# A change to a kernel

A Trainium2 kernel in raw Bass. Each change is traced through the code before it is run; then its result is given, and at the end why.

## The inputs

From the reference program:

~~~python
D_MODEL = 2048
BATCH = 1
SEQ = 256
DEPTH = 1
EPS = 1e-6
NSA_HEAD_DIM = 128
NSA_HEADS = D_MODEL // 256
NSA_KV_GROUPS = 2
NSA_HPG = NSA_HEADS // NSA_KV_GROUPS
NSA_WIDTH = NSA_HEADS * NSA_HEAD_DIM
NSA_KV_WIDTH = NSA_KV_GROUPS * NSA_HEAD_DIM
CMP_BLOCK = 32
CMP_STRIDE = 16
SLC_BLOCK = 64
SLC_TOPK = 16
WINDOW = 512
Q_BLOCK = 128
SEL_BIG = 1e6
RWKV_HEAD_DIM = 64
RWKV_HEADS = D_MODEL // 128
RWKV_WIDTH = RWKV_HEADS * RWKV_HEAD_DIM
W_RANK = 64
A_RANK = 64
G_RANK = 160
LNX_EPS = 64e-5
NSA_COLS = NSA_WIDTH + 6 * NSA_KV_WIDTH + 3 * NSA_HEADS
RWKV_COLS = 3 * RWKV_WIDTH + W_RANK + A_RANK + G_RANK
IN_COLS = NSA_COLS + RWKV_COLS
MIX_WIDTH = NSA_WIDTH + RWKV_WIDTH
MEM_TOKENS = 256
MEM_HEADS = 4
MEM_HEAD_DIM = D_MODEL // MEM_HEADS
N_GROUPS = 4
EXPERTS_PER_GROUP = 8
N_EXPERTS = N_GROUPS * EXPERTS_PER_GROUP
TOP_K_INNER = 2
EXPERT_FF = 256
kernel_name = "hymba_nsa_rwkv7_hiermoe_layer"
~~~

The reference program's inputs, by name, type and shape:

~~~text
x: float32 [1, 256, 2048]
mem: float32 [1, 256, 2048]
ln1_g: float32 [1, 2048]
w_in: float32 [1, 2048, 5944]
cmp_pos_k: float32 [1, 32, 128]
cmp_w1_k: float32 [1, 4096, 128]
cmp_w2_k: float32 [1, 128, 128]
cmp_pos_v: float32 [1, 32, 128]
cmp_w1_v: float32 [1, 4096, 128]
cmp_w2_v: float32 [1, 128, 128]
nsa_norm_g: float32 [1, 1024]
rwkv_mu: float32 [1, 3360]
rwkv_w0: float32 [1, 1024]
rwkv_w_up: float32 [1, 64, 1024]
rwkv_a0: float32 [1, 1024]
rwkv_a_up: float32 [1, 64, 1024]
rwkv_g_up: float32 [1, 160, 1024]
rwkv_k_k: float32 [1, 1024]
rwkv_k_a: float32 [1, 1024]
rwkv_r_k: float32 [1, 16, 64]
rwkv_lnx_g: float32 [1, 1024]
rwkv_lnx_b: float32 [1, 1024]
w_out: float32 [1, 2048, 2048]
ln_mem_g: float32 [1, 2048]
ln2_g: float32 [1, 2048]
wq_mem: float32 [1, 2048, 2048]
wk_mem: float32 [1, 2048, 2048]
wv_mem: float32 [1, 2048, 2048]
wo_mem: float32 [1, 2048, 2048]
ln3_g: float32 [1, 2048]
router_group_w: float32 [1, 2048, 4]
router_group_b: float32 [1, 4]
router_expert_w: float32 [1, 2048, 32]
router_expert_b: float32 [1, 32]
moe_w_gate: float32 [1, 32, 2048, 256]
moe_w_up: float32 [1, 32, 2048, 256]
moe_w_down: float32 [1, 32, 256, 2048]
lnf_g: float32 [2048]
~~~

## The kernel

This version passes the check below. Parts that the changes do not touch are left out, as marked.

~~~python
from contextlib import ExitStack
import concourse.bass as bass
from concourse import mybir
F32 = mybir.dt.float32
F32R = mybir.dt.float32r
I32 = mybir.dt.int32
ALU = mybir.AluOpType
ACT = mybir.ActivationFunctionType
AX = mybir.AxisListType
P = 128
T, D = 256, 2048
NT = T // P
NC = D // P
# ... lines 14 to 20 left out
CH = 64
NCH = T // CH
HEADS = (slice(0, CH), slice(CH, 2 * CH))
# ... lines 24 to 26 left out
MH, MHD = 4, 512
NGR, EPG, NE, FF = 4, 8, 32, 256
# ... lines 29 to 35 stand in the diff
NPW = 5
PW = 1024
BIG = -1e30
class Progress:
    def __init__(self, sem, steps):
        self.sem, self.steps, self.n = sem, list(steps), 0
        self.value = {k: i + 1 for i, k in enumerate(self.steps)}
        assert len(self.value) == len(self.steps)
    def at(self, key):
        return self.sem, self.value[key]
    def mark(self, key):
        assert self.steps[self.n] == key, (self.steps[self.n], key)
        self.n += 1
        return self.sem, 1
def decoder_layer(nc, x_in, mem, ln1_g, w_in, cmp_pos_k, cmp_w1_k, cmp_w2_k, cmp_pos_v, cmp_w1_v,
# ... lines 51 to 55 left out
    with ctx:
        def sem(name):
            return ctx.enter_context(nc.semaphore(name))
        ARENA = 52992
# ... lines 60 to 63 left out
        def over(name, at, *dims, dtype=F32R):
            return nc.alloc_sbuf_tensor_at(name, [P, *dims], dtype, offset=arena_base + 4 * at)
# ... lines 66 to 69 left out
            def take(self, *dims):
                n = 1
                for d in dims:
                    n *= d
                assert self.at + n <= self.end, (self.at, n, self.end)
                k = int(self.at >= FIXED)
                assert k or self.at + n <= FIXED
                v = arenas[k][:, self.at - k * FIXED:self.at + n - k * FIXED]
                self.at += n
                if len(dims) == 1:
                    return v
                names = "abcde"[:len(dims)]
                kw = {c: d for c, d in zip(names[1:], dims[1:])}
                return v.rearrange(f"p ({' '.join(names)}) -> p {' '.join(names)}", **kw)
        UN = NC * UC
        fixed = Region(0, FIXED)
        ring = fixed.take(RING, UN)
        hT_at = fixed.at
        hT = fixed.take(NC, T)
        concat_at = fixed.at
        concatT = fixed.take(NC, T)
        ident = fixed.take(P)
# ... lines 92 to 100 left out
        warm = fixed.take(2)
# ... lines 102 to 110 left out
        masks = r1.take(9, CH)
# ... lines 112 to 145 left out
        r1.at = piece_at[4] + 2 * PW
# ... lines 147 to 158 left out
        keep2 = r2.at
# ... lines 160 to 174 left out
        sums = r2.take(2, 4)
# ... lines 176 to 183 left out
        square_junk = over("square_junk", start + NC // 2 * T, NT, D, dtype=mybir.dt.bfloat16)
        assert start + NC * T <= nsa_end
        x = r3.take(NT, D)
        x_end = r3.at
# ... lines 188 to 191 left out
        oT = concatT
        qmT = over("memory_queries", start, NC, T, dtype=F32)
# ... lines 194 to 214 stand in the diff
        tTs = r5.take(2, P)
        G = over("slot_onehots", r5.at, NT, 4 * CAP, dtype=F32)
        r5.take(NT, 4 * CAP)
        Gt = over("scatter_onehots", entries_end, 2, NT, P)
        G_all = over("entry_onehots", entries_end, NT, 2 * T)
        slot_weight, half_factor, factor2 = r5.take(2), r5.take(2), r5.take(2)
# ... lines 221 to 226 left out
        def unit_of(p, kind, e):
            if kind == 2:
                return 6 * p + (6 if p < NPAIR - 1 else 4) + e
            return 6 * p - (2 if p else 0) + (4 if p and kind else 2 * kind) + e
        assert sorted(unit_of(p, k, e) for p in range(NPAIR) for k in range(3) for e in range(2)) == list(range(6 * NPAIR))
# ... lines 232 to 256 stand in the diff
        def slot(s):
            return ring[:, s, :]
# ... lines 259 to 266 left out
        bank = [ctx.enter_context(nc.psum_tensor(f"bank{i}", [P, 512], F32)) for i in range(8)]
# ... lines 268 to 302 left out
        index = {k: n for n, k in enumerate(keys)}
        LOOPS = (("wout", w_out[0]), ("wq", wq_mem[0]), ("wo", wo_mem[0]))
        NLU = D // UC
# ... lines 306 to 320 left out
        class Chain:
            def __init__(self, eng, s):
                self.eng, self.s, self.n = eng, s, 0
            def __call__(self, ins):
                self.n += 1
                ins.then_inc(self.s, 1)
                self.eng.wait_ge(self.s, self.n)
        TOKMAJOR = ("vs", "vw", "mv")
        act_proj = Progress(sem("act_projection_copied"), keys)
        pool_c = Progress(sem("pool_constants"), ["warm", "clear", "ident", "masks", "nsa", "moe"])
        pe_c = Progress(sem("pe_params"), ["prm", "gates"])
        dve_c = Progress(sem("dve_params"), ["prm", "mixm", "gds", "gates"])
        act_c = Progress(sem("act_params"), ["tm"])
        LV = range(1, 6)
        pe_rw = Progress(sem("pe_rwkv"), [
# ... lines 336 to 342 left out
        act_rw = Progress(sem("act_rwkv"), [
# ... lines 344 to 347 left out
        dve_rw = Progress(sem("dve_rwkv"), [
# ... lines 349 to 355 left out
        pool_rw = Progress(sem("pool_rwkv"), [
# ... lines 357 to 359 left out
        SUMMED = {"na": 16, "n2": 24, "n3": 32, "nf": 40}
        squared = sem("act_squared")
        NORMS = ("n1", "nm", "na", "n2", "n3")
        fills = {k: (4 if k == "na" else 8) for k in NORMS}
        act_n = Progress(sem("act_norm"), [k for n in NORMS + ("nf",) for k in ([("n1", q, tt) for tt in range(NT) for q in ("sq", "sqrt")]
                                               if n == "n1" else ([] if n in SUMMED else [(n, "sq")]) + [(n, "sqrt")])])
        dve_n = Progress(sem("dve_norm"), [k for n in NORMS for k in
# ... lines 367 to 373 left out
        act_h1 = Progress(sem("tokens_hi"), range(8))
        act_mh = Progress(sem("mem_hi"), range(8))
        dve_ml = Progress(sem("mem_lo"), range(8))
        pe_n = Progress(sem("pe_norm"), [(n, f) for n in NORMS for f in range(fills[n])])
        HT = [(h, tt) for h in range(NH) for tt in range(NT)]
        NHT = len(HT)
        pe_a = Progress(sem("pe_nsa"), ["h", "sum", "kv"] + [
# ... lines 381 to 383 left out
        dve_a = Progress(sem("dve_nsa"), ["cube", "gelu", "kcmp"] + [
            k for i in range(NHT) for k in (("m", i), ("p", i))])
        act_a = Progress(sem("act_nsa"), ["hcw", "hc", "th"] + [
# ... lines 387 to 389 left out
        pool_a = Progress(sem("pool_nsa"), ["blk"])
# ... lines 391 to 396 left out
        PAIRS = NLU // 2
        WC = 2 * UC
# ... lines 399 to 407 left out
        pe_m = Progress(sem("pe_mem"), [k for w, h in MEM_ORDER
                                        for k in ([(w, h, 0), (w, h, 1)] if w == "s" else [(w, h)])])
        dve_m = Progress(sem("dve_mem"), [k for h in range(MH) for k in
                                          [("m", h, 0), ("m", h, 1), ("p", h, 0), ("p", h, 1)]])
        act_m = Progress(sem("act_mem"), [k for w, h in MEM_ORDER
# ... lines 413 to 416 left out
            return bank[4 + 3 * (h % 2)]
# ... lines 418 to 424 stand in the diff
        onehot_g = sem("moe_slot_onehot")
        pe_hs, act_hs, dve_hs = sem("moe_gathered"), sem("moe_gathered_odd"), sem("moe_gathered_even")
        act_pair, dve_pair, pool_pair = sem("moe_first_pair_odd"), sem("moe_first_pair_even"), sem("moe_pair_copied")
# ... lines 428 to 432 left out
        over_full, over_done = sem("round_weights_full"), sem("round_pair_done")
# ... lines 434 to 488 left out
        def flat(ap):
            return ap.rearrange("p a b -> p (a b)")
        block = ctx.enter_context(nc.Block())
        @block.sync
        def _(sp):
# ... lines 494 to 505 left out
            sp.wait_ge(*pool_c.at("clear"))
# ... lines 507 to 547 left out
            def load_unit(expert, kind, i, full):
                if kind < 2:
                    for gu, src in enumerate((moe_w_gate, moe_w_up)):
                        w = src[0, bass.ds(expert, 1)].rearrange("e (p c) n -> p (e c) n", p=P)
                        sp.dma_start(gate_up_unit(i)[:, gu], w[:, kind * (NC // 2):kind * (NC // 2) + NC // 2, :])\
                            .then_inc(full, 16)
                else:
                    w = moe_w_down[0, bass.ds(expert, 1)].rearrange("e (c p) n -> p (e c) n", p=P)
                    for f in range(2):
                        sp.dma_start(down_unit(i)[:, f, :], w[:, f, :]).then_inc(full, 16)
# ... lines 558 to 560 left out
            for n, (_, w) in enumerate(LOOPS):
# ... lines 562 to 571 left out
                if n == 2:
# ... lines 573 to 575 left out
                    sp.dma_start(lnp, ln3_g[0].rearrange("(p c) -> p c", p=P)).then_inc(s_late, 16)
                    sp.dma_start(rw[:, :, 0:NGR], router_group_w[0].rearrange("(c p) n -> p c n", p=P)).then_inc(s_late, 16)
                    sp.dma_start(rw[:, :, NGR:], router_expert_w[0].rearrange("(c p) n -> p c n", p=P)).then_inc(s_late, 16)
                    sp.dma_start(rb[:, 0:NGR], router_group_b[0].partition_broadcast(P)).then_inc(s_late, 16)
                    sp.dma_start(rb[:, NGR:], router_expert_b[0].partition_broadcast(P)).then_inc(s_late, 16)
# ... lines 581 to 589 left out
            def pair_free(p, kind):
                u = unit_of(p, kind, 0)
                for e in range(2):
                    before = u + e - NSLOT
                    for q in range(NPAIR):
                        for k in range(3):
                            if before in (unit_of(q, k, 0), unit_of(q, k, 1)):
                                sp.wait_ge(*((pe_dq, 4 * q + 4) if k == 2 else (pe_gu, 2 * q + k + 1)))
# ... lines 598 to 603 left out
            load_expert(0, 1, 1)
            load_expert(1, 0, 0)
# ... lines 606 to 612 stand in the diff
                pair_free(p, 0)
# ... lines 614 to 620 stand in the diff
            with sp.If(nov > 0):
                with sp.Fori(0, ROUNDS - 1) as r:
                    with sp.Fori(0, NPAIR) as j:
                        v = r * NPAIR + j
# ... lines 625 to 631 stand in the diff
                sp.wait_ge(*dve_n.at(("nf", "out", f)))
                sp.dma_start(out[0, tt * P:tt * P + P, cs], x[:, tt, cs]).then_inc(s_out, 16)
            sp.wait_ge(s_out, 128)
        @block.tensor
        def _(pe):
# ... lines 637 to 639 left out
            def product(k):
# ... lines 641 to 662 left out
                if key[0] in TOKMAJOR:
                    if r == 0:
                        pe.matmul(b2(n % 2, 4), zer, bc(zer.unsqueeze(1), 4, P), start=True, stop=False)
                    half = k % 8 // 4
# ... lines 667 to 670 left out
                else:
                    half, c = divmod(r, NC)
# ... lines 673 to 701 left out
            for f in range(8):
# ... lines 703 to 705 left out
                if f == 1:
                    pe.wait_ge(s_prm, 16 * 18)
                    pe.wait_ge(*pool_c.at("ident"))
                    pe.transpose(bank[2][:, 0:P], tA[:, 0, 0:P], ident)
                    pe.transpose(bank[2][:, P:2 * P], tB[:, 0, 0:P], ident).then_inc(*pe_c.mark("prm"))
# ... lines 711 to 1060 left out
            for what, h in MEM_ORDER:
                if what == "s":
                    memory_scores(h)
                elif what == "t":
                    memory_transposes(h)
                else:
                    memory_values(h)
            looped_tokens(2, normed, (SRC_MEM + MH // 2, SRC_MEM + MH))
# ... lines 1069 to 1075 stand in the diff
                if f in (3, 5, 7):
                    logits(2 * f - 6)
# ... lines 1078 to 1090 stand in the diff
                for t in range(NT):
                    pe.matmul(at, ones, upto[:, t, :], start=t == 0, stop=False)
                if tt == 0:
                    pe.matmul(at, minus, routed[:, 1, :], start=False, stop=False)
                mm = pe.matmul(at, not_before, routed[:, tt, :], start=False, stop=True)
            mm.then_inc(*pe_r.mark("pos"))
            for src, at in ((routed, 0), (upto, 64)):
# ... lines 1098 to 1104 stand in the diff
                for tt in range(NT):
                    for part in range(2):
                        mm = pe.matmul(bank[gather_bank(c)][:, :], h3[:, c, part, tt, :], G_all[:, tt, :],
                                       start=tt + part == 0, stop=tt + part == 2)
                mm.then_inc(pe_hs, 1)
# ... lines 1110 to 1116 left out
            def pair_slots(p):
                if p == 0:
                    pe.wait_ge(*dve_r.at("weights"))
                if p % 2 == 0:
                    pe.wait_ge(onehot_g, p // 2 + 1)
                if p == 1:
                    pe.wait_ge(dve_gt, 1)
# ... lines 1124 to 1133 stand in the diff
                half = q // 2
                def place(e):
                    return unit_of(p, half, e) % NSLOT
                if q % 2 == 0:
                    for e in range(2):
                        pe.wait_ge(unit_full[place(e)], 32 * (unit_of(p, half, e) // NSLOT + 1))
# ... lines 1140 to 1149 stand in the diff
                for j in range(2):
                    mm = pe.transpose(bank[b][:, j * P:j * P + P], hid[:, j * P:j * P + P], ident)
                return mm
            def down_quarter(q, i):
                for f in range(2):
                    for e in range(2):
                        o = slice(e * CAP, e * CAP + CAP)
                        mm = pe.matmul(bank[4 + q][o, :], tTs[:, f, o], down_unit(i(e))[:, f, q * 512:q * 512 + 512],
                                       start=f == 0, stop=f == 1)
                return mm
# ... lines 1160 to 1162 left out
            def down(p):
                pe.wait_ge(act_tT, p + 1)
                for e in range(2):
                    u = unit_of(p, 2, e)
                    pe.wait_ge(unit_full[u % NSLOT], 32 * (u // NSLOT + 1))
                if p:
                    pe.wait_ge(dve_sc, 8 * p)
                for q in range(4):
                    down_quarter(q, lambda e: unit_of(p, 2, e) % NSLOT).then_inc(pe_dq, 1)
# ... lines 1172 to 1176 left out
            def scatter(p, q):
                for f in (2 * q, 2 * q + 1):
# ... lines 1179 to 1181 left out
                        pe.wait_ge(dve_sc, 8 * p + f - 3)
                    elif f < 2:
# ... lines 1184 to 1190 stand in the diff
                if p:
                    pair_slots(p)
                    hidden_transposes(p - 1)
# ... lines 1194 to 1199 stand in the diff
                    scatter(p - 1, 1)
                else:
# ... lines 1202 to 1211 left out
            with pe.If(nov > 0):
                with pe.Fori(0, ROUNDS - 1) as r:
                    with pe.Fori(0, NPAIR) as j:
                        v = r * NPAIR + j
                        pe.wait_ge(over_g, v * 2 + 2)
                        slots(0, lambda tt: round_weights[:, tt, :], 1, 0, 1, 2 * P).then_inc(over_gt, 1)
# ... lines 1218 to 1230 stand in the diff
                                pe.wait_ge(over_lo, v * 4 + f // 2 + 1)
                            if f >= 2:
# ... lines 1233 to 1235 left out
        def _(act):
            act_self_ = Chain(act, act_self)
            A = nc.scalar.activation
            def root(name):
                act.wait_ge(*dve_n.at((name, "var")))
                A(rms_s, rms_r, ACT.Sqrt).then_inc(*act_n.mark((name, "sqrt")))
# ... lines 1242 to 1274 left out
            act.wait_ge(*pool_c.at("warm"))
            ready(ACT.Sqrt, 0)
            for tt in range(NT):
# ... lines 1278 to 1281 left out
                A(rms_s[:, tt:tt + 1], rms_r[:, tt:tt + 1], ACT.Sqrt).then_inc(*act_n.mark(("n1", "sqrt", tt)))
# ... lines 1283 to 1292 left out
            def piece_rounded(p):
# ... lines 1294 to 1302 left out
                nc.scalar.copy(piece_half(p, 0), raw_piece(p)).then_inc(piece_hi, 1)
# ... lines 1304 to 1317 left out
            act.wait_ge(*pool_c.at("masks"))
# ... lines 1319 to 1323 left out
            A(gds[0:32, 1, :], z[0:32, 3, :], ACT.Tanh, scale=0.5).then_inc(*act_c.mark("tm"))
            for n in range(2, FIRST):
                gap()
            for g in range(NGRP):
# ... lines 1328 to 1364 left out
                for c in range(NCH):
                    act.wait_ge(*pe_rw.at(("Z", g, c)))
                    nc.scalar.copy(flat(Zs), bank[2][:, 0:P]).then_inc(*act_rw.mark(("Zs", g, c)))
# ... lines 1368 to 1372 left out
                nc.scalar.copy(flat(tA), bank[7][:, :]).then_inc(*act_rw.mark(("ys", g)))
# ... lines 1374 to 1376 left out
                A(small_v, small_v, ACT.Sqrt).then_inc(*act_rw.mark(("sq2", g)))
# ... lines 1378 to 1406 left out
            nc.scalar.copy(flat(hc), bank[2][:, P:P + 64]).then_inc(*act_a.mark("hc"))
# ... lines 1408 to 1418 left out
            for i in range(NHT + 2):
# ... lines 1420 to 1435 left out
                if 0 < i <= NHT:
# ... lines 1437 to 1443 left out
                    nc.scalar.copy(t_[0:NCMP, 4, :], bank[6][0:NCMP, 0:P]).then_inc(*act_a.mark(("t", i - 1)))
# ... lines 1445 to 1447 left out
                if i > 1:
                    h, tt = HT[i - 2]
                    act.wait_ge(*pe_a.at(("o", i - 2)))
                    nc.scalar.copy(ya[:, tt, h * P:h * P + P], bank[7][:, 0:P]).then_inc(*act_a.mark(("o", i - 2)))
                    act.wait_ge(*act_a.at(("o", i - 2)))
                    if i > 2:
                        act.wait_ge(squared, i - 2)
                    A(junk, ya[:, tt, h * P:h * P + P], ACT.Square, accum_out=rms_p[:, tt, h:h + 1])\
                        .then_inc(squared, 1)
                    gap2()
            def loop_half(s, h):
                nc.scalar.copy(lspl[2 * s + h][:, 0, :], slot(s)[:, h * HU:h * HU + HU]).then_inc(loop_hi, 1)
# ... lines 1460 to 1462 left out
                    loop_half(s, h)
# ... lines 1464 to 1470 stand in the diff
                    if out_copy or weights:
                        act.wait_ge(pe_loop, 2 * i + n * NLU + s + 1)
                    if out_copy:
                        for half in range(2):
                            ins = nc.scalar.copy(qmT[:, bass.ds(4 * i + 2 * s + half, 1), :],
# ... lines 1476 to 1493 left out
            def tokens_hi(i):
                for tt in range(NT):
                    ins = A(h3_part(0, tt, i), x_part(tt, i), ACT.Copy)
                ins.then_inc(*act_r.mark(("h3hi", i)))
# ... lines 1498 to 1507 left out
            for f in range(8):
                normed_hi("n2", f, c_ln2, lambda c: over_concat[:, c, :]).then_inc(src_hi, 1)
# ... lines 1510 to 1514 left out
            act.wait_ge(*dve_n.at(("n2", "factor")))
            for what, h in MEM_ORDER:
# ... lines 1517 to 1523 left out
                elif what == "t":
# ... lines 1525 to 1527 left out
                    nc.scalar.copy(flat(mpT[:, h % 2]), turned_bank(h)[:, :]).then_inc(*act_m.mark(("t", h)))
# ... lines 1529 to 1539 left out
            loop_stream(2, last=True)
            tokens_hi(PAIRS - 1)
            root("n3")
            ready(ACT.Exp, 3)
            act.wait_ge(*pe_r.at("flat"))
            nc.scalar.copy(lgT[0:36, :], bank[2][0:36, 0:T]).then_inc(*act_r.mark("flat"))
            act.wait_ge(*dve_r.at("gd"))
            A(ge, gd_, ACT.Exp).then_inc(*act_r.mark("ge"))
            act.wait_ge(*dve_r.at("m2"))
            A(e2, m2, ACT.Exp).then_inc(*act_r.mark("e2"))
            def gathered(q, first):
                for c in (4 * q + 1, 4 * q + 3):
                    act.wait_ge(pe_hs, c + 1)
                    A(hs[:, c, :], bank[gather_bank(c)][:, :], ACT.Copy, scale=lnp[:, c:c + 1]).then_inc(act_hs, 1)
# ... lines 1554 to 1560 stand in the diff
            def hidden(b):
                return nc.scalar.copy(tTs[:, :, :], b2(b, 4)[:, 0:2, :])
            def down_hi(q):
                return nc.scalar.copy(osp[q % 2][:, 0, :], bank[4 + q][:, :])
# ... lines 1565 to 1567 left out
            def down(p, q):
                act.wait_ge(pe_dq, 4 * p + q + 1)
# ... lines 1570 to 1572 left out
            act.wait_ge(*dve_r.at("base"))
            first = [act.value_load(base_i[0:1, e:e + 1], min_val=0, max_val=2 * T - CAP) for e in range(2)]
            for q in range(4):
                gathered(q, first)
            act.wait_ge(*dve_r.at("ovi"))
            nov = act.value_load(count_i[0:1, 0:1], min_val=0, max_val=1)
            for p in range(NPAIR):
# ... lines 1580 to 1584 left out
                act.wait_ge(pe_gu, 2 * p + 2)
# ... lines 1586 to 1590 left out
            with act.If(nov > 0):
# ... lines 1592 to 1605 left out
                act.wait_ge(over_done, (ROUNDS - 1) * NPAIR + 1)
                A(warmed[:, 0:2], warm, ACT.Sqrt)
            for f in range(8):
                q, tt = divmod(f, 2)
                act.wait_ge(dve_sc, 8 * (NPAIR - 1) + f + 1)
                A(final_junk[:, f, :], x[:, tt, q * 512:q * 512 + 512], ACT.Square,
                  accum_out=rms_p[:, tt, q:q + 1]).then_inc(squared, 1)
            root("nf")
        @block.vector
        def _(dve):
            link = Chain(dve, dve_self)
            V = nc.vector
            def rms_var(name, n):
                if name in SUMMED:
                    dve.wait_ge(squared, SUMMED[name])
# ... lines 1621 to 1649 left out
            dve.wait_ge(*pool_c.at("ident"))
            for tt in range(NT):
                r_, s_ = rms_r[:, tt:tt + 1], rms_s[:, tt:tt + 1]
                dve.wait_ge(*act_n.at(("n1", "sq", tt)))
                V.tensor_scalar(r_, s_, 1.0 / D, EPS, ALU.mult, ALU.add).then_inc(*dve_n.mark(("n1", "var", tt)))
# ... lines 1655 to 1734 left out
                V.tensor_tensor(tA, tD, tA, ALU.subtract).then_inc(*dve_rw.mark(("D", g)))
# ... lines 1736 to 1910 left out
            def tokens_lo(i):
                dve.wait_ge(*act_r.at(("h3hi", i)))
# ... lines 1913 to 1915 left out
            def loop_stream(n, residual=True, last=False):
                def step(i, s, weights):
                    if residual and s == 1:
                        for tt in range(NT):
                            if tt == 0:
                                dve.wait_ge(pe_first, i + PAIRS * (n // 2) + 1)
# ... lines 1922 to 1948 left out
            V.tensor_scalar(query_factor, rms_r, MHD ** -0.5, None, ALU.mult).then_inc(*dve_n.mark(("n2", "factor")))
            dve.wait_ge(*dve_n.at(("n2", "factor")))
# ... lines 1951 to 1979 left out
            for f in range(8):
                normed_out("n3", f, c_ln3)
                if f == 1:
                    rms_var("n3", D)
                if f == 3:
                    rms_factor("n3").then_inc(*dve_n.mark(("n3", "factor")))
# ... lines 1986 to 1991 stand in the diff
            def first_only(dst, eq, w):
# ... lines 1993 to 2001 left out
            TT(gd_, lg[:, :, 0:NGR], bc(rmax.unsqueeze(2), 2, NGR), ALU.subtract).then_inc(*dve_r.mark("gd"))
            dve.wait_ge(*dve_r.at("gd"))
# ... lines 2004 to 2006 left out
            TT(goh, goh, bc(rtop.unsqueeze(2), 2, NGR), ALU.is_equal).then_inc(*dve_r.mark("goh"))
            dve.wait_ge(*dve_r.at("goh"))
# ... lines 2009 to 2017 left out
            V.tensor_reduce(m2, d8, AX.X, ALU.max).then_inc(*dve_r.mark("m2"))
            dve.wait_ge(*dve_r.at("m2"))
# ... lines 2020 to 2026 left out
            V.tensor_tensor_scan(flat(upto), flat(by_tile), flat(routed), 0.0, ALU.mult, ALU.add)\
                .then_inc(*dve_r.mark("routed"))
            dve.wait_ge(*pe_r.at("pos"))
# ... lines 2030 to 2040 left out
            ins.then_inc(*dve_r.mark("all"))
# ... lines 2042 to 2047 left out
            dve.wait_ge(*pe_r.at("cnt"))
# ... lines 2049 to 2051 left out
            V.tensor_copy(base_i, base).then_inc(*dve_r.mark("base"))
            slot_numbers().then_inc(*dve_r.mark("posm"))
            link(V.tensor_reduce(osum[:, 0:1], bank[0][:, 0:NE], AX.X, ALU.max))
            link(V.tensor_scalar(osum[:, 1:2], osum[:, 0:1], float(CAP), None, ALU.is_gt))
            V.tensor_copy(count_i[:, 0:1], osum[:, 1:2]).then_inc(*dve_r.mark("ovi"))
            def expert_weights():
                dve.wait_ge(*act_r.at("ge"))
                link(V.tensor_reduce(pg, ge, AX.X, ALU.add))
                link(V.reciprocal(pg, pg))
                link(TT(pg, pg, factor2, ALU.mult))
                dve.wait_ge(*act_r.at("e2"))
                link(V.tensor_scalar(w1_, e2, 1.0, None, ALU.add))
                link(V.reciprocal(w1_, w1_))
                link(TT(w1_, w1_, pg, ALU.mult))
                link(TT(w2_, w1_, e2, ALU.mult))
                link(V.tensor_scalar(w1_, w1_, 0.5, None, ALU.mult))
                link(V.tensor_scalar(w2_, w2_, 0.5, None, ALU.mult))
                link(TT(c8, o1, bc(w1_.unsqueeze(2), 2, EPG), ALU.mult))
                link(TT(eq8, o2, bc(w2_.unsqueeze(2), 2, EPG), ALU.mult))
                link(TT(c8, c8, eq8, ALU.add))
                V.tensor_copy(comb[:, :, :, 0], bc(rms_r.unsqueeze(2), 2, NPAIR))
                for t in range(NT):
                    for e in range(2):
# ... lines 2075 to 2083 stand in the diff
                    dve.wait_ge(pe_hs, c + 1)
# ... lines 2085 to 2091 stand in the diff
                for e in range(2):
                    o = slice(e * CAP, e * CAP + CAP)
# ... lines 2094 to 2119 left out
                added(scatter_bank(f), f).then_inc(dve_sc, 1)
            dve.wait_ge(*dve_r.at("base"))
# ... lines 2122 to 2128 stand in the diff
                    down(p - 1, 0)
                    down(p - 1, 1)
# ... lines 2131 to 2146 left out
            with dve.If(nov > 0):
                V.tensor_copy(osum[:, 0:1], osum[:, 1:2]).then_inc(over_done, 1)
                with dve.Fori(0, ROUNDS - 1) as r:
                    V.tensor_scalar(edge, edge, float(CAP), None, ALU.add).then_inc(over_base, 1)
# ... lines 2151 to 2154 left out
                    TT(late_entry, entry, bc(edge.unsqueeze(1), 2, NE), ALU.is_gt).then_inc(over_base, 1)
                    dve.wait_ge(over_base, r * 5 + 3)
                    TT(posm, entry, bc(base.unsqueeze(1), 2, NE), ALU.subtract).then_inc(over_base, 1)
                    dve.wait_ge(over_base, r * 5 + 4)
                    TT(posm, posm, late_entry, ALU.mult).then_inc(over_base, 1)
                    with dve.Fori(0, NPAIR) as j:
# ... lines 2161 to 2163 left out
                        V.tensor_copy(round_weights, comb[:, :, bass.ds(j, 1), :].rearrange("p t o c -> p t (o c)"))
                        V.tensor_copy(round_pos, posm[:, :, bass.ds(j * 2, 2)]).then_inc(over_g, 1)
                        dve.wait_ge(over_g, v * 2 + 1)
                        for tt in range(NT):
# ... lines 2168 to 2175 stand in the diff
                        dve.wait_ge(over_th, v + 1)
                        hidden_1(0).then_inc(over_h1, 1)
# ... lines 2178 to 2196 left out
        def _(pool):
            link = Chain(pool, pool_self)
            G_ = nc.gpsimd
            def select(ap, op, base, pattern, ch, fill=0.0):
                return G_.affine_select(out=ap, in_=ap, compare_op=op, fill=fill, base=base, pattern=pattern,
                                        channel_multiplier=ch)
            G_.memset(warm, 0.0).then_inc(*pool_c.mark("warm"))
            G_.memset(tA[:, 0, 0:P], 0.0)
            G_.memset(tB[:, 0, 0:P], 0.0).then_inc(*pool_c.mark("clear"))
            link(G_.memset(ident, 0.0))
            link(select(ident, ALU.not_equal, 0, [[-1, P]], 1, fill=1.0))
            G_.memset(zraw, 0.0).then_inc(*pool_c.mark("ident"))
# ... lines 2209 to 2242 left out
            G_.tensor_copy(maskc[:, 0, 15:16], maskc[:, 0, 15:16]).then_inc(*pool_c.mark("masks"))
# ... lines 2244 to 2271 left out
            for tt in range(NT):
                link(G_.memset(biasw[:, tt, :], 0.0))
                link(select(biasw[:, tt, :], ALU.is_ge, tt * P, [[-1, T]], 1, fill=BIG))
            G_.tensor_copy(biasw[:, 0, 0:1], biasw[:, 0, 0:1]).then_inc(*pool_c.mark("nsa"))
            pool.wait_ge(pe_loop, NLT)
            iota = G_.iota
            link(iota(ioti[:, 0:8], [[-1, 8]], base=8, channel_multiplier=0))
            link(G_.tensor_copy(wtie, ioti[:, 0:8]))
            G_.memset(ones, 1.0)
            G_.memset(minus, -1.0)
            link(G_.memset(not_before, -1.0))
            link(select(not_before, ALU.is_ge, 0, [[-1, P]], 1))
            link(G_.memset(by_tile, 1.0))
# ... lines 2285 to 2304 stand in the diff
                        ins = G_.tensor_scalar(G[:, tt, e * CAP:e * CAP + CAP], iota_r, posm[:, tt, 4 * k + e:4 * k + e + 1],
                                               None, ALU.is_equal)
                ins.then_inc(onehot_g, 1)
# ... lines 2308 to 2313 stand in the diff
        "rwkv_k_a", "rwkv_r_k", "rwkv_lnx_g", "rwkv_lnx_b", "w_out", "ln_mem_g", "ln2_g", "wq_mem", "wk_mem",
        "wv_mem", "wo_mem", "ln3_g", "router_group_w", "router_group_b", "router_expert_w", "router_expert_b",
        "moe_w_gate", "moe_w_up", "moe_w_down", "lnf_g"]
_OUTS = [((1, T, D), "float32")]
# ... lines 2318 to 2328 left out
    for i, (shape, dtype) in enumerate(_OUTS):
# ... lines 2330 to 2335 left out
~~~

## The check

Each version is built for the chip and then run in the instruction-level simulator with its race detector on. The run must end, and the outputs must be finite and agree with the reference within bounds. A version can fail by a data race, a semaphore race, a deadlock, NaN or inf, wrong values, a read of memory that it has not written, or a refusal by the build. The simulator fills memory that was never written with NaN and refuses most reads of bytes that still belong to an earlier tile. The race detector takes semaphore waits and drains, with what follows from them, as order. Queue order serves between TensorE's matmuls and transposes, except in the row-tile case below; on another engine it does not order a compute instruction's write after an earlier compute instruction's read, whatever the distance. It also counts as data races, when nothing orders them, two engines on one PSUM bank and 32-partition quadrant, reads included; two matmuls from different row tiles of one tiling mode into one bank and quadrant; and two Pool instructions in which different Q7 cores both read or both write the same 16 partitions, the cores being counted from each operand's start partition. A wait on an engine's compute instruction covers its earlier compute instructions. Most reads of SBUF or PSUM bytes last written under another tensor's name are refused, padding included.

## Change 1, to the kernel above

~~~diff
--- before.py
+++ after.py
@@ -29,7 +29,7 @@
 CAP = 64
 NPAIR, NQUAD = NE // 2, NE // 4
 ROUNDS = T // CAP
-NSLOT = 7
+NSLOT = 8
 UC = 256
 RING = 4
 NPB = 6
@@ -194,21 +194,25 @@
         HU = UN // 2
         entries_end = start + NC * 2 * T
         assert entries_end + NT * 2 * T <= keep2 - UN
-        units_at = (keep2 - UN, 0, UN, 2 * UN, 3 * UN, concat_at, ARENA - UN)
+        units_at = (keep2 - UN, 0, UN, 2 * UN, 3 * UN, concat_at, ARENA - UN, hT_at)
         expert_unit = [over(f"expert_unit{i}", at, UN, dtype=F32)[:, :] for i, at in enumerate(units_at)]
         h3 = over("h3_by_chunk", start, NC, 2, NT, P)
         hs = over("entries_by_expert", start, NC, 2 * T, dtype=F32)
-        hs_pair = over("pair_entries", hT_at, 2, NC, P, dtype=F32)
         r5 = Region(x_end, ARENA - UN)
-        rw, rb, lnp = r5.take(NC, 36), r5.take(36), r5.take(NC)
+        lnp, rb = r5.take(NC), r5.take(36)
+        hs_pair = over("pair_entries", -(-r5.at // 8) * 8, NC, P, dtype=F32)
+        rw, iota_e, not_before = r5.take(NC, 36), r5.take(2 * T), r5.take(P)
+        ones, minus, lgT = r5.take(P), r5.take(P), r5.take(T)
+        by_tile, upto, lg = r5.take(2, NE), r5.take(2, NE), r5.take(2, 36)
+        rtmp = r5.take(2, NE)
+        first_entry, last_entry, entry_sum = r5.take(2), r5.take(2), r5.take(2)
+        r5.take(-(-(x_end + NC + 36) // 8) * 8 + NC * P - r5.at)
         r5.at = -(-r5.at // 8) * 8
         def take_over(name, *dims):
             v = over(name, r5.at, *dims)
             r5.take(*dims)
             return v
-        late_square_junk = [over(f"late_square_junk{i}", at, D, dtype=mybir.dt.bfloat16)
-                            for i, at in enumerate((entries_end, r5.at))]
-        assert r5.at + D // 2 <= ARENA - 2 * UN and entries_end + D // 2 <= keep2 - UN
+        late_square_junk = over("late_square_junk", entries_end, 2, NT, 512, dtype=mybir.dt.bfloat16)
         osp = [take_over(f"down_hi_lo_{i}", 2, 512) for i in range(2)]
         hid = r5.take(FF)
         thm = r5.take(FF)
@@ -232,25 +236,18 @@
         lspl = [over(f"loop_split{i}", at, 2, HU) for i, at in
                 enumerate((2 * UN, 3 * UN, ARENA - 2 * UN, ARENA - UN))]
         over_hT, over_concat = over("act_over_hT", hT_at, NC, T), over("act_over_concat", concat_at, NC, T)
-        lnf = expert_unit[6][:, 0:D]
+        lnf = expert_unit[unit_of(NPAIR - 1, 0, 0) % NSLOT][:, 0:D]
         final_junk = over("final_square_junk", start, 8, 512, dtype=mybir.dt.bfloat16)
-        iota_e = r5.take(2 * T)
-        iota_r = iota_e[:, 0:CAP]
-        not_before, ones, minus = r5.take(P), r5.take(P), r5.take(P)
-        by_tile, upto = r5.take(2, NE), r5.take(2, NE)
-        first_entry, last_entry, entry_sum = r5.take(2), r5.take(2), r5.take(2)
+        iota_r = r5.take(CAP)
         entry, late_entry = r5.take(2, NE), r5.take(2, NE)
         edge, base = r5.take(NE), r5.take(NE)
-        lg = r5.take(2, 36)
         gd_, ge, geq, goh = (r5.take(2, NGR) for _ in range(4))
         rmax, rtop, pg, m2, e2, w1_, w2_ = (r5.take(2) for _ in range(7))
         d8, eq8, o1, o2, c8 = (r5.take(2, EPG) for _ in range(5))
-        rtmp = r5.take(2, NE)
         comb = r5.take(2, NPAIR, 3)
         routed, posm = r5.take(2, NE), r5.take(2, NE)
         wtie = r5.take(EPG)
         osum = r5.take(2)
-        lgT = r5.take(T)
         ioti = small_i[:, 0:P]
         base_i = small_i[:, P // 2:P // 2 + NE]
         count_i = ctx.enter_context(nc.sbuf_tensor("visit_counts", [P, 4], I32))
@@ -418,7 +415,7 @@
         def output_banks(h):
             return (2, 3) if h % 2 else (5, 6)
         pe_r = Progress(sem("pe_router"), ["flat", "logits", "pos", "cnt"])
-        dve_r = Progress(sem("dve_router"), ["h3lo", "gd", "goh", "m2", "routed", "all", "base", "posm", "ovi", "weights"])
+        dve_r = Progress(sem("dve_router"), ["h3lo", "flat", "gd", "goh", "m2", "routed", "all", "base", "posm", "ovi", "weights"])
         act_r = Progress(sem("act_router"), [("h3hi", i) for i in range(NLU // 2)] + ["flat", "ge", "e2"])
         unit_full = [sem(f"expert_unit{i}_full") for i in range(NSLOT)]
         pe_gu, pe_dq = sem("moe_gate_up_half"), sem("moe_down_quarter")
@@ -606,7 +603,7 @@
             sp.wait_ge(pe_loop, NLT)
             load_expert(1, 0, 1)
             load_expert(0, 2, 0)
-            sp.wait_ge(pe_gu, 1)
+            sp.wait_ge(*pe_r.at("flat"))
             load_expert(0, 2, 1)
             pair_free(1, 1)
             for p in range(2, NPAIR):
@@ -614,7 +611,7 @@
                 pair_free(p - 1, 2)
                 pair_free(p, 1)
             pair_free(NPAIR - 1, 2)
-            sp.wait_ge(pe_dq, 4 * NPAIR - 4)
+            sp.wait_ge(pe_gu, 2 * NPAIR - 1)
             sp.dma_start(lnf, lnf_g.partition_broadcast(P)).then_inc(s_late, 16)
             sp.wait_ge(*dve_r.at("ovi"))
             nov = sp.value_load(count_i[0:1, 0:1], min_val=0, max_val=1)
@@ -625,7 +622,7 @@
                         sp.wait_ge(over_done, v + 1)
                         for kind in range(3):
                             for e in range(2):
-                                load_unit(j * 2 + e, kind, 2 * kind + e, over_full)
+                                load_unit(j * 2 + e, kind, 2 * kind + e + 1, over_full)
             for f in range(8):
                 tt, q = divmod(f, 4)
                 cs = slice(q * (D // 4), q * (D // 4) + D // 4)
@@ -1069,7 +1066,8 @@
             def logits(c0):
                 pe.wait_ge(*dve_n.at(("n3", "out", c0 // 2 + 1)))
                 for c in range(c0, c0 + 4):
-                    mm = pe.matmul(bank[2][0:36, 0:T], rw[:, c, :], hT[:, c, :], start=c == 0, stop=c == NC - 1)
+                    r = c % 2 * 64
+                    mm = pe.matmul(bank[2][r:r + 36, 0:T], rw[:, c, :], hT[:, c, :], start=c < 2, stop=c >= NC - 2)
                 return mm
             for f in range(8):
                 token_transpose("n3", f, 2 * NLU, lambda i: dve_n.at(("n3", "out", i)))
@@ -1078,13 +1076,17 @@
             logits(12).then_inc(*pe_r.mark("flat"))
             def keep_busy(n):
                 for i in range(n):
-                    pe.matmul(bank[7][:, 0:T], hT[:, i, 0:P], hT[:, i, :], start=True, stop=True)
-            keep_busy(1)
+                    pe.matmul(bank[7][:, 0:T], h3[:, i, 0, 0, :], flat(h3[:, i, 0]), start=True, stop=True)
+            pe.wait_ge(*act_r.at(("h3hi", PAIRS - 1)))
+            keep_busy(4)
             pe.wait_ge(*act_r.at("flat"))
+            pe.wait_ge(*dve_r.at("flat"))
             for tt in range(NT):
-                mm = pe.transpose(bank[3][:, tt * 64:tt * 64 + 36], lgT[0:36, tt * P:tt * P + P], ident[0:36, 0:36])
+                for r in (0, 64):
+                    mm = pe.matmul(bank[3][:, tt * 64:tt * 64 + 36], lgT[r:r + 36, tt * P:tt * P + P],
+                                   ident[r:r + 36, r:r + 36], start=r == 0, stop=r == 64)
             mm.then_inc(*pe_r.mark("logits"))
-            keep_busy(10)
+            keep_busy(32)
             pe.wait_ge(*dve_r.at("routed"))
             for tt in range(NT):
                 at = bank[3][:, 64 * tt:64 * tt + NE]
@@ -1098,7 +1100,7 @@
                 for tt in range(NT):
                     mm = pe.matmul(bank[0][:, at:at + NE], ones, src[:, tt, :], start=tt == 0, stop=tt == 1)
             mm.then_inc(*pe_r.mark("cnt"))
-            keep_busy(8)
+            keep_busy(14)
             def gather(c):
                 if c >= 4:
                     pe.wait_ge(act_hs if c % 2 else dve_hs, (c - 4) // 2 + 1)
@@ -1124,10 +1126,10 @@
                 elif p:
                     pe.wait_ge(dve_sc, 8 * (p - 1))
                 slots(p % 2 * P, lambda tt: comb[:, tt, p, :], 2, 0, 3, 0).then_inc(pe_gt, 1)
-            def gate_up_chunk(b, c, k, i):
+            def gate_up_chunk(b, c, i):
                 for e in range(2):
                     o = slice(e * CAP, e * CAP + CAP)
-                    mm = pe.matmul(bank[b][o, :].rearrange("p (g n) -> p g n", g=2), hs_pair[:, k, c, o],
+                    mm = pe.matmul(bank[b][o, :].rearrange("p (g n) -> p g n", g=2), hs_pair[:, c, o],
                                    gate_up_unit(i(e))[:, :, c % (NC // 2), :], start=c == 0, stop=c == NC - 1)
                 return mm
             def gate_up(p, q):
@@ -1140,10 +1142,10 @@
                 if p == 0:
                     pe.wait_ge(act_pair, q + 1)
                     pe.wait_ge(dve_pair, q + 1)
-                else:
-                    pe.wait_ge(pool_pair, p)
+                elif q % 2 == 0:
+                    pe.wait_ge(pool_pair, 2 * p + half - 1)
                 for c in range(4 * q, 4 * q + 4):
-                    mm = gate_up_chunk(p % 2, c, p % 2, place)
+                    mm = gate_up_chunk(p % 2, c, place)
                 if q % 2:
                     mm.then_inc(pe_gu, 1)
             def hidden_turned(b):
@@ -1184,7 +1186,7 @@
                         pe.wait_ge(dve_gt, min(p + 2, NPAIR))
                     scattered(scatter_bank(f), f, q, p % 2).then_inc(pe_sc, 1)
             pe.wait_ge(*dve_r.at("all"))
-            for c in range(NC):
+            for c in range(8):
                 gather(c)
             for p in range(NPAIR):
                 gate_up(p, 0)
@@ -1194,6 +1196,9 @@
                 gate_up(p, 1)
                 if p:
                     down(p - 1)
+                else:
+                    for c in range(8, NC):
+                        gather(c)
                 gate_up(p, 2)
                 if p:
                     scatter(p - 1, 0)
@@ -1218,13 +1223,13 @@
                         pe.wait_ge(over_full, v * 192 + 192)
                         pe.wait_ge(over_copied, v + 1)
                         for c in range(NC):
-                            mm = gate_up_chunk(0, c, 0, lambda e: 2 * (c // (NC // 2)) + e)
+                            mm = gate_up_chunk(0, c, lambda e: 2 * (c // (NC // 2)) + e + 1)
                         mm.then_inc(over_gu, 1)
                         pe.wait_ge(over_hid, v + 1)
                         hidden_turned(0).then_inc(over_tr, 1)
                         pe.wait_ge(over_tT, v + 1)
                         for q in range(4):
-                            mm = down_quarter(q, lambda e: 4 + e)
+                            mm = down_quarter(q, lambda e: 5 + e)
                         mm.then_inc(over_down, 1)
                         for f in range(8):
                             if f % 2 == 0:
@@ -1464,7 +1469,9 @@
             def squares(i, n):
                 for tt in range(NT):
                     act.wait_ge(out_loop, n * NLU + tt + 3 + 2 * i)
-                    A(late_square_junk[tt][:, i * WC:i * WC + WC] if n else square_junk[:, tt, bass.ds(i * WC, WC)], x[:, tt, bass.ds(i * WC, WC)], ACT.Square,
+                    if n and i >= 2:
+                        act.wait_ge(squared, SUMMED["n2"] + NT * (i - 2) + tt + 1)
+                    A(late_square_junk[:, i % 2, tt, :] if n else square_junk[:, tt, bass.ds(i * WC, WC)], x[:, tt, bass.ds(i * WC, WC)], ACT.Square,
                       accum_out=rms_p[:, tt, bass.ds(i, 1)]).then_inc(squared, 1)
             def loop_stream(n, out_copy=False, last=False, square_last=True):
                 def step(i, s, weights):
@@ -1554,7 +1561,7 @@
                 act.wait_ge(act_hs, 2 * q + 2)
                 o = slice(4 * q + 1, 4 * q + 4, 2)
                 for e in range(2):
-                    ins = nc.scalar.copy(hs_pair[:, 0, o, e * CAP:e * CAP + CAP], hs[:, o, bass.ds(first[e], CAP)])
+                    ins = nc.scalar.copy(hs_pair[:, o, e * CAP:e * CAP + CAP], hs[:, o, bass.ds(first[e], CAP)])
                 ins.then_inc(act_pair, 1)
             def tanh(b):
                 return A(thm, bank[b][:, 0:FF], ACT.Tanh, scale=half_factor[:, b:b + 1])
@@ -1986,6 +1993,8 @@
                     dve.wait_ge(*dve_n.at(("n3", "factor")))
                     V.tensor_tensor(factor2, rms_r, rms_r, ALU.mult)
                     tokens_lo(PAIRS - 1).then_inc(*dve_r.mark("h3lo"))
+            dve.wait_ge(*pe_r.at("flat"))
+            V.tensor_copy(lgT[64:100, :], bank[2][64:100, 0:T]).then_inc(*dve_r.mark("flat"))
             dve.wait_ge(*pool_c.at("moe"))
             dve.wait_ge(*pe_r.at("logits"))
             TT = V.tensor_tensor
@@ -2075,9 +2084,9 @@
                         ins = TT(comb[:, t, :, 1 + e].rearrange("p (g j) -> p g j", g=NGR), bc(goh[:, t].unsqueeze(2), NGR, EPG // 2),
                                  bc(c8[:, t].rearrange("p (j e) -> p e j", e=2)[:, e].unsqueeze(1), NGR, EPG // 2), ALU.mult)
                 ins.then_inc(*dve_r.mark("weights"))
-            def pair_copied(k, o, first):
+            def pair_copied(o, first):
                 for e in range(2):
-                    ins = V.tensor_copy(hs_pair[:, k, o, e * CAP:e * CAP + CAP], hs[:, o, bass.ds(first[e], CAP)])
+                    ins = V.tensor_copy(hs_pair[:, o, e * CAP:e * CAP + CAP], hs[:, o, bass.ds(first[e], CAP)])
                 return ins
             def gathered(q, first):
                 for c in (4 * q, 4 * q + 2):
@@ -2085,7 +2094,7 @@
                     V.tensor_scalar(hs[:, c, :], bank[gather_bank(c)][:, :], lnp[:, c:c + 1], None, ALU.mult)\
                         .then_inc(dve_hs, 1)
                 dve.wait_ge(dve_hs, 2 * q + 2)
-                pair_copied(0, slice(4 * q, 4 * q + 3, 2), first).then_inc(dve_pair, 1)
+                pair_copied(slice(4 * q, 4 * q + 3, 2), first).then_inc(dve_pair, 1)
             def slots(turned, at, b, c0, into):
                 V.tensor_copy(Gt[:, into, :, :], bank[turned][:, at:at + 2 * P].rearrange("p (a b) -> p a b", a=2))
                 V.tensor_scalar(half_factor[:, into:into + 1], bank[b][:, c0:c0 + 1], 0.5, None, ALU.mult)
@@ -2122,7 +2131,8 @@
             first = [dve.value_load(base_i[0:1, e:e + 1], min_val=0, max_val=2 * T - CAP) for e in range(2)]
             for q in range(4):
                 gathered(q, first)
-            expert_weights()
+                if q == 1:
+                    expert_weights()
             for p in range(NPAIR):
                 pair_slots(p)
                 if p:
@@ -2168,8 +2178,8 @@
                             ins = TT(G[:, tt, 0:P].rearrange("p (e s) -> p e s", s=CAP), bc(iota_r.unsqueeze(1), 2, CAP),
                                      bc(round_pos[:, tt, :].unsqueeze(2), 2, CAP), ALU.is_equal)
                         ins.then_inc(over_g, 1)
-                        pair_copied(0, slice(0, NC), [dve.value_load(base_i[0:1, bass.ds(j * 2 + e, 1)], min_val=0,
-                                                                     max_val=2 * T - CAP) for e in range(2)])\
+                        pair_copied(slice(0, NC), [dve.value_load(base_i[0:1, bass.ds(j * 2 + e, 1)], min_val=0,
+                                                                  max_val=2 * T - CAP) for e in range(2)])\
                             .then_inc(over_copied, 1)
                         dve.wait_ge(over_gt, v + 1)
                         slots(1, 0, 1, 2 * P, 0).then_inc(over_slots, 1)
@@ -2285,20 +2295,22 @@
             G_.memset(by_tile[:, 1, 0:1], 0.0)
             link(iota(ioti, [[1, P]], base=1, channel_multiplier=0))
             link(G_.tensor_copy(iota_e[:, 0:P], ioti))
+            G_.tensor_copy(iota_r, ioti[:, 0:CAP])
             for k in range(1, 2 * T // P):
                 ins = G_.tensor_scalar(iota_e[:, k * P:k * P + P], iota_e[:, 0:P], float(k * P), None, ALU.add)
             ins.then_inc(*pool_c.mark("moe"))
             def copied_pair(p):
-                if p > 1:
-                    pool.wait_ge(pe_gu, 2 * p - 2)
-                for e in range(2):
-                    at = pool.value_load(base_i[0:1, 2 * p + e:2 * p + e + 1], min_val=0, max_val=2 * T - CAP)
-                    ins = G_.tensor_copy(hs_pair[:, p % 2, :, e * CAP:e * CAP + CAP], hs[:, :, bass.ds(at, CAP)])
-                ins.then_inc(pool_pair, 1)
+                first = [pool.value_load(base_i[0:1, 2 * p + e:2 * p + e + 1], min_val=0, max_val=2 * T - CAP)
+                         for e in range(2)]
+                for half in range(2):
+                    pool.wait_ge(pe_gu, 2 * p + half - 1)
+                    o = slice(NC // 2 * half, NC // 2 * half + NC // 2)
+                    for e in range(2):
+                        ins = G_.tensor_copy(hs_pair[:, o, e * CAP:e * CAP + CAP], hs[:, o, bass.ds(first[e], CAP)])
+                    ins.then_inc(pool_pair, 1)
             pool.wait_ge(*dve_r.at("posm"))
             for k in range(NQUAD):
                 if k:
-                    copied_pair(2 * k)
                     pool.wait_ge(pe_gt, 2 * k)
                 for tt in range(NT):
                     for e in range(4):
@@ -2308,6 +2320,8 @@
                 if k == 0:
                     pool.wait_ge(act_hs, NC // 2)
                     pool.wait_ge(dve_hs, NC // 2)
+                else:
+                    copied_pair(2 * k)
                 copied_pair(2 * k + 1)
 _INS = ["x", "mem", "ln1_g", "w_in", "cmp_pos_k", "cmp_w1_k", "cmp_w2_k", "cmp_pos_v", "cmp_w1_v", "cmp_w2_v",
         "nsa_norm_g", "rwkv_mu", "rwkv_w0", "rwkv_w_up", "rwkv_a0", "rwkv_a_up", "rwkv_g_up", "rwkv_k_k",
~~~

### Trace

1. Hunks in order.
- NSLOT goes from 7 to 8; unit 7 sits at `hT_at`.
- `hs_pair` loses its pair dimension and moves over `rw`, `iota_e`, `not_before`, `ones`, `minus`, `lgT`, `by_tile`, `upto`, `lg`, `rtmp` and the entry scalars. `late_square_junk` shrinks to `[2, NT, 512]`.
- `lnf` follows the ring; `iota_r` gets its own bytes.
- `dve_r` gains "flat". SP waits change for unit 7 and for `lnf`; round units shift by one.
- `logits` splits over bank 2 partitions 0:36 and 64:100. `keep_busy` reads `h3`, with counts 4, 32 and 14. The logit transposes become pairs of matmuls into bank 3.
- Gathers 8..15 move between `gate_up(0, 1)` and `gate_up(0, 2)`. The `pool_pair` count becomes two per pair.
- ACT squares reuse junk with a wait; DVE copies the upper logits; `expert_weights` moves after gather group 1; Pool copies pairs in halves.

2. Space under `hs_pair`. Words taken after `lnp, rb`: 576 + 512 + 128 + 128 + 128 + 256 = 1728. Adding 64 + 64 + 72 + 64 + 6 gives 1998. The pair buffer needs 16*128 = 2048 from a start rounded up to 8, so the closing `r5.take(...)` has 50 to 57 words. It is positive, and nothing kept for longer falls under `hs_pair`.

3. Are those constants dead when `hs_pair` is first written? DVE writes it after `slot_numbers()` and two `link(...)` waits, which cover its earlier reads. ACT's first group waits `base` and `pe_hs` 4 and writes chunks 1 and 3, which fall in `rw`, whose last reader precedes "flat". ACT's second group waits `pe_hs` 8. PE gather 4 needs `dve_hs` 1, which DVE reaches after "ovi", so `iota_e` and the rest have been read. PE's reads of `ones` and `not_before` precede every gather. This is closed for the printed readers; the body of `slot_numbers` is left out.

4. Unit 7: `unit_of(0, 2, 1)` = 7, loaded by `load_expert(0, 2, 1)` behind `sp.wait_ge(*pe_r.at("flat"))`. The last printed reader of `hT` is `logits(12)`, which carries that mark, and `keep_busy` no longer reads `hT`. No read is left behind the load.

5. `lnf`: `unit_of(15, 0, 0)` = 90 - 2 + 0 = 88, and 88 % 8 = 0. That slot is read by `gate_up(15, 0..1)`, whose mark makes `pe_gu` 31 = 2*16 - 1, which is the new wait. Unit 96 would be the next user and does not exist, since units end at 95. In the rounds, units 1..6 are loaded, so slot 0 is left alone. PE indices `2 * (c // 8) + e + 1` and `5 + e` match SP's `2 * kind + e + 1`.

6. `logits`: c=0 starts partitions 0:36 and c=1 starts 64:100. The first clears quadrants 0 and 1 and the second quadrants 2 and 3, as the Trainium skill's PSUM page defines the zero region. Neither start clears the other group. ACT reads quadrants 0 and 1 while DVE reads quadrants 2 and 3, and that page says different quadrants of one bank may be accessed together. Both readers wait "flat".

7. `keep_busy(n)` runs `for i in range(n)` on `h3[:, i, 0, 0, :]` and `flat(h3[:, i, 0])`. `h3 = over("h3_by_chunk", start, NC, 2, NT, P)`, and `NC = D // P` = 2048 // 128 = 16, so legal i is 0..15.
- Call 1: n=4, i = 0..3, in range.
- Call 2: `keep_busy(32)`, i = 0..31. Trip 15 is the last legal one. Trip 16 names word start + 16*512 = start + 8192, which is exactly `entries_end`. Trip 31 names start + 15872.
- Call 3: n=14, in range.
Is there a modulo or a clamp? None is printed in the loop, and the old body had none either, with its largest count at 10. The second call therefore indexes past dimension 1 of `h3` sixteen times. The bytes there belong to `late_square_junk`, `G_all` or `Gt`, never to `h3_by_chunk`. Whether the indexing itself raises or the read is refused later, the access is out of bounds.

8. The logit matmuls: for each tt, r=0 reads `lgT[0:36]` and r=64 reads `lgT[64:100]`, both into `bank[3][:, tt*64 : tt*64+36]`. K=36 needs a 64-row tile, so the two are row tiles 0 and 64, and both write all four quadrants of bank 3 with the second accumulating on the first. The Trainium skill's PSUM page says two TensorE writes from different row tiles into one bank and quadrant collide. The waits `act_r.at("flat")` and `dve_r.at("flat")` precede the loop and none stands between the matmuls. This is a second fault, a race, provided both take the 64-row mode.

9. Gathers: 0..7 feed `gate_up(0, 0)` and `gate_up(0, 1)`, which need `act_pair` and `dve_pair` 1 and 2. Those come from chunks 0..3 and 4..7, so no cycle arises. Gather 8 needs `dve_hs` 3, produced from chunk 4. `expert_weights` waits only for `ge` and `e2`, which ACT issued earlier. The definition of `gather_bank` is left out, so its separation from bank 0 is not shown.

10. Pool counts: pair p, half h waits `pe_gu` 2p + h - 1. For p=1 that is 1, then 2; for p=15, 29 and 30. PE waits `pool_pair` 2p + half - 1: 1 and 2 for p=1, 29 and 30 for p=15. Half 0 overwrites chunks 0..7 after `gate_up(p-1, 1)`. The counts agree. The new order puts one-hots for k before `copied_pair(2k)`, with `pe_gt` 2k due from `pair_slots(2k-1)`, which PE reaches after `gate_up(2k-1, ...)` fed by the previous copy. No deadlock appears.

11. Squares: for i=2, tt=0 the wait is `squared` 24 + 0 + 1 = 25, the first square of this norm, which used slot 0, tt 0. For i=7, tt=1 it is 24 + 10 + 2 = 36. Reuse is ordered.

12. Weighing: the out-of-range index on `h3` is certain on any schedule and is met while instructions are being formed, or at the latest when trip 16 reads. The row-tile pair in bank 3 would be reported only once the program is simulated. The forecast is an access out of bounds, with the PSUM race as the alternative.

Verdict before the run: it reads memory that it has not written, or goes out of bounds (chance of passing: 3 in 100).

### Result

The version was refused by the build.

~~~text
IndexError: index 16 for dimension 1 is out of range [0, 16) for [128, 16, 2, 2, 128]. Note bass does not support negative indexing.
  line 2346, in kernel: decoder_layer(nc, *args)
  line 632, in decoder_layer: @block.tensor
  line 1089, in _: keep_busy(32)
  line 1079, in keep_busy: pe.matmul(bank[7][:, 0:T], h3[:, i, 0, 0, :], flat(h3[:, i, 0]), start=True, stop=True)
~~~

## Trying a fix

Step 7 found this: `keep_busy(32)` lets `i` reach 16 on dimension 1 of `h3`, whose legal range is [0, 16). The index has to wrap at `NC`. Step 8 names a second fault, row tiles 0 and 64 in bank 3, cured here by a wait between them.

~~~diff
--- before.py
+++ after.py
@@ -415,5 +415,5 @@
         def output_banks(h):
             return (2, 3) if h % 2 else (5, 6)
-        pe_r = Progress(sem("pe_router"), ["flat", "logits", "pos", "cnt"])
+        pe_r = Progress(sem("pe_router"), ["flat", "half", "logits", "pos", "cnt"])
         dve_r = Progress(sem("dve_router"), ["h3lo", "flat", "gd", "goh", "m2", "routed", "all", "base", "posm", "ovi", "weights"])
         act_r = Progress(sem("act_router"), [("h3hi", i) for i in range(NLU // 2)] + ["flat", "ge", "e2"])
@@ -1077,14 +1077,16 @@
             def keep_busy(n):
                 for i in range(n):
-                    pe.matmul(bank[7][:, 0:T], h3[:, i, 0, 0, :], flat(h3[:, i, 0]), start=True, stop=True)
+                    pe.matmul(bank[7][:, 0:T], h3[:, i % NC, 0, 0, :], flat(h3[:, i % NC, 0]), start=True, stop=True)
             pe.wait_ge(*act_r.at(("h3hi", PAIRS - 1)))
             keep_busy(4)
             pe.wait_ge(*act_r.at("flat"))
             pe.wait_ge(*dve_r.at("flat"))
-            for tt in range(NT):
-                for r in (0, 64):
+            for r in (0, 64):
+                if r:
+                    pe.wait_ge(*pe_r.at("half"))
+                for tt in range(NT):
                     mm = pe.matmul(bank[3][:, tt * 64:tt * 64 + 36], lgT[r:r + 36, tt * P:tt * P + P],
-                                   ident[r:r + 36, r:r + 36], start=r == 0, stop=r == 64)
-            mm.then_inc(*pe_r.mark("logits"))
+                                   ident[r:r + 36, r:r + 36], start=r + tt == 0, stop=r == 64)
+                mm.then_inc(*pe_r.mark("logits" if r else "half"))
             keep_busy(32)
             pe.wait_ge(*dve_r.at("routed"))
~~~

The wrapped index stays in 0..15, and `h3hi` covers those chunks. The `half` wait orders row tile 0 before row tile 64. Only the first matmul may start, since a second start would clear the first block's written bits; the other block finds them clear and overwrites. Progress values shift together through `at`. Remaining risks are faults behind the build error: rounding of logits in the identity matmuls, the reused junk and the left-out bodies. Passing is somewhat likelier than not. Chance of passing: 60 in 100.

The patched version stopped with an error in the simulator.

~~~text
RuntimeError: I-8409: start=False matmul into bank3 outside an open accumulation group in that PSUM bank (none started, already stopped, or the data belongs to another group): missing start=True?
~~~

### A second try, on top of the first

The index fault is gone, since the build went through; the patch for bank 3 fell short. The message names I-8409, a `start=False` matmul into `bank3` with no open group. Printed code does not number instructions, but the first try's regrouped loop runs `r` = 0 for both `tt`, and `start=r + tt == 0` opens only columns 0:36. At `tt` = 1, `r` = 64, columns 64:100 are written with `start=False` after the `stop=True` at `tt` = 0, `r` = 64 has closed the group in that bank, so that matmul is the likely one. A `start=True` at `tt` = 1, `r` = 0 would clear the written bits of columns 0:36 before their second term. A repair must open, fill and stop one block before the next opens, with both row tiles still ordered. Returning to the order `tt` outside, `r` inside, with a wait between every two of the four matmuls, supplies both.

~~~diff
--- before.py
+++ after.py
@@ -415,5 +415,6 @@
         def output_banks(h):
             return (2, 3) if h % 2 else (5, 6)
-        pe_r = Progress(sem("pe_router"), ["flat", "half", "logits", "pos", "cnt"])
+        turns = [("turn", 0), ("turn", 1), ("turn", 2), "logits"]
+        pe_r = Progress(sem("pe_router"), ["flat"] + turns + ["pos", "cnt"])
         dve_r = Progress(sem("dve_router"), ["h3lo", "flat", "gd", "goh", "m2", "routed", "all", "base", "posm", "ovi", "weights"])
         act_r = Progress(sem("act_router"), [("h3hi", i) for i in range(NLU // 2)] + ["flat", "ge", "e2"])
@@ -1082,11 +1083,11 @@
             pe.wait_ge(*act_r.at("flat"))
             pe.wait_ge(*dve_r.at("flat"))
-            for r in (0, 64):
-                if r:
-                    pe.wait_ge(*pe_r.at("half"))
-                for tt in range(NT):
-                    mm = pe.matmul(bank[3][:, tt * 64:tt * 64 + 36], lgT[r:r + 36, tt * P:tt * P + P],
-                                   ident[r:r + 36, r:r + 36], start=r + tt == 0, stop=r == 64)
-                mm.then_inc(*pe_r.mark("logits" if r else "half"))
+            for n, turn in enumerate(turns):
+                tt, r = n // 2, n % 2 * 64
+                if n:
+                    pe.wait_ge(*pe_r.at(turns[n - 1]))
+                mm = pe.matmul(bank[3][:, tt * 64:tt * 64 + 36], lgT[r:r + 36, tt * P:tt * P + P],
+                               ident[r:r + 36, r:r + 36], start=r == 0, stop=r == 64)
+                mm.then_inc(*pe_r.mark(turn))
             keep_busy(32)
             pe.wait_ge(*dve_r.at("routed"))
~~~

Each block now opens with `start=True` at `r` = 0 and stops at `r` = 64 before the next start, so that start clears bits no matmul still needs. Three waits order the four matmuls and thus both changes of row tile. Each turn waits only on an earlier matmul, so no cycle arises, and `logits` still stands for all four. Faults later in the router or experts, and the rounding of logits in these matmuls, remain possible; passing is likelier than not. Chance of passing: 68 in 100.

The patched version passed the check.

The run confirms that the wrapped index and the four ordered matmuls pass together; it was not made on a chip. The patch cures the fault for the check and keeps `keep_busy(32)` whole. No run had the row tiles unordered with the index mended, so the three waits are not proven needed. They give up any overlap of those matmuls. The row tile goes 0, 64, 0, 64, so it changes three times, and "both changes of row tile" counts one too few. "A repair must open, fill and stop one block" is too strong: one zero matmul over both blocks could open them, as `zer` does in `product`.

## Why change 1 failed

The deciding rule is the builder's: a plain Python index must lie inside the dimension it names, and it is tested while the operand is being formed. Before the change `keep_busy` had no reduction either; its counts of 1, 10 and 8 on `hT`, whose chunk dimension is also `NC`, were what kept it in range.

With `i % NC` the 32 matmuls walk the 16 chunks twice. Each starts and stops its own group in bank 7, so a repeated chunk only repeats an operand.

The first try's run adds a rule of the simulator, as its message puts it: a `start=False` matmul is refused outside an open accumulation group in that PSUM bank. In the first try the `stop=True` at `r` = 64, `tt` = 0 had closed that group before the matmul at `r` = 64, `tt` = 1, although by the Trainium skill's PSUM page the written bits alone would make that matmul accumulate. This fault came with the first try's regrouped loop and was not hidden in change 1, where each block had its own start.

On a chip. The build refuses this version, so no program exists and nothing reaches a chip.

The trace in hindsight. Step 7 found the cause but left open "Whether the indexing itself raises or the read is refused later", and step 12 then chose an access out of bounds. The index is a plain Python integer from `range(n)` against a fixed dimension, so no instruction was run: this is a refusal by the build.

Step 7 also misplaced the bytes. From `entries_end`, `G_all` and `late_square_junk` cover 1024 words each and `Gt` 512, from the same start. Chunks are 512 words, so only trips 16 and 17 fall there; trips 18 to 31 lie beyond.

Step 11 checks a case that does not occur. `NLU = D // UC` is 8 and `PAIRS = NLU // 2` is 4, so `i` in `squares` ends at 3, and the largest wait is for i=3, tt=1: 24 + 2 + 2 = 28. A wait for 36 would exceed the 32 that `SUMMED` gives for "n3". The reuse is still ordered.

Step 8's second fault was never reported, since no run reached the unordered pair. The Trainium skill's PSUM page supports it if the two products take row tiles at 0 and 64 of one tiling mode. The patched version does not have it: a wait stands at each change of row tile.

To carry over. When a static loop's trip count is raised and its variable indexes a tensor dimension, compare the largest count with that dimension. With plain Python indices an overrun stops the build, before any simulator check.
